# A change to a kernel

A Trainium2 kernel in raw Bass. Each change is traced through the code before it is run; then its result is given, and at the end why.

## The inputs

From the reference program:

~~~python
D_MODEL = 1024
BATCH = 1
SEQ = 512
DEPTH = 2
D_MIX = D_MODEL
RET_HEADS = 8
RET_DK = 64
RET_DV = 64
RET_CHUNK = 128
ROPE_BASE = 10000.0
NSA_HEADS = 8
NSA_KV_HEADS = 2
NSA_GROUP = NSA_HEADS // NSA_KV_HEADS
NSA_DH = 64
CMP_BLOCK = 32
CMP_STRIDE = 16
CMP_HIDDEN = 4 * NSA_DH
SLC_BLOCK = 64
SLC_TOPN = 16
WINDOW = 512
Q_BLOCK = 128
D_FF = 2816
CONV_WIDTH = 3
RMS_EPS = 1e-6
SEL_FORCE = 1e3
NEG_INF = -1e30
IN_SPLITS = (RET_HEADS * RET_DK, RET_HEADS * RET_DK, RET_HEADS * RET_DV, RET_HEADS * RET_DV, NSA_HEADS * NSA_DH, 6 * NSA_KV_HEADS * NSA_DH, 3 * NSA_HEADS)
IN_COLS = 2 * RET_HEADS * RET_DK + 2 * RET_HEADS * RET_DV + NSA_HEADS * NSA_DH + 6 * NSA_KV_HEADS * NSA_DH + 3 * NSA_HEADS
kernel_name = 'hybrid_retnet_nsa_convffn_sandwich'
_drawn_inputs = setup_inputs
def setup_inputs(seed: int = 0) -> dict:
    key = jax.random.key(seed)
    ks = jax.random.split(key, 24)
    nrm = lambda k, shape, s: jax.random.normal(k, shape, jnp.float32) * s
    gain = lambda k: 1.0 + 0.05 * jax.random.normal(k, (DEPTH, D_MODEL), jnp.float32)
    L = CMP_BLOCK * NSA_DH
    return {
        'x': nrm(ks[0], (BATCH, SEQ, D_MODEL), 1.0),
        'ln_mix_pre': gain(ks[1]),
        'ln_mix_post': gain(ks[2]),
        'ln_ffn_pre': gain(ks[3]),
        'ln_ffn_post': gain(ks[4]),
        'w_in': nrm(ks[5], (DEPTH, D_MODEL, IN_COLS), D_MODEL ** -0.5),
        'w_out': nrm(ks[6], (DEPTH, D_MIX, D_MODEL), D_MIX ** -0.5),
        'cmp_k_pos': nrm(ks[7], (DEPTH, CMP_BLOCK, NSA_DH), 0.1),
        'cmp_k_w1': nrm(ks[8], (DEPTH, L, CMP_HIDDEN), L ** -0.5),
        'cmp_k_b1': nrm(ks[9], (DEPTH, CMP_HIDDEN), 0.01),
        'cmp_k_w2': nrm(ks[10], (DEPTH, CMP_HIDDEN, NSA_DH), CMP_HIDDEN ** -0.5),
        'cmp_k_b2': nrm(ks[11], (DEPTH, NSA_DH), 0.01),
        'cmp_v_pos': nrm(ks[12], (DEPTH, CMP_BLOCK, NSA_DH), 0.1),
        'cmp_v_w1': nrm(ks[13], (DEPTH, L, CMP_HIDDEN), L ** -0.5),
        'cmp_v_b1': nrm(ks[14], (DEPTH, CMP_HIDDEN), 0.01),
        'cmp_v_w2': nrm(ks[15], (DEPTH, CMP_HIDDEN, NSA_DH), CMP_HIDDEN ** -0.5),
        'cmp_v_b2': nrm(ks[16], (DEPTH, NSA_DH), 0.01),
        'ffn_w_up': nrm(ks[17], (DEPTH, D_MODEL, 2 * D_FF), D_MODEL ** -0.5),
        'ffn_conv_w': nrm(ks[18], (DEPTH, CONV_WIDTH, 2 * D_FF), CONV_WIDTH ** -0.5),
        'ffn_conv_b': nrm(ks[19], (DEPTH, 2 * D_FF), 0.01),
        'ffn_w_down': nrm(ks[20], (DEPTH, D_FF, D_MODEL), D_FF ** -0.5),
    }
def setup_inputs(seed=0):
    import zlib
    import numpy as np
    out = dict(_drawn_inputs(seed))
    spreads = {}
    factors = {'cmp_k_pos': 6.716,
     'cmp_k_b1': 64.0,
     'cmp_k_b2': 64.0,
     'cmp_v_b1': 8.0,
     'cmp_v_b2': 4.471,
     'ffn_conv_b': 4.197}
    for name, (base, spread) in spreads.items():
        noise = np.random.default_rng([zlib.crc32(name.encode()), seed]).standard_normal(out[name].shape)
        drawn = base * np.exp(spread * noise) if base else spread * noise
        out[name] = jnp.asarray(drawn.astype(out[name].dtype))
    for name, factor in factors.items():
        out[name] = (out[name] * factor).astype(out[name].dtype)
    return out
~~~

## The kernel

This version passes the check below. Parts that the changes do not touch are left out, as marked.

~~~python
from contextlib import ExitStack
import numpy as np
import concourse.bass as bass
from concourse import mybir
F32 = mybir.dt.float32
F32R = mybir.dt.float32r
BF16 = mybir.dt.bfloat16
ACT = mybir.ActivationFunctionType
ALU = mybir.AluOpType
AXX = mybir.AxisListType.X
P = 128
DEPTH, SEQ, D = 2, 512, 1024
T = SEQ // P
# ... lines 14 to 20 left out
HID = 4 * DH
# ... lines 22 to 33 left out
C_T = 0
C_TV = C_T + 16
# ... lines 36 to 49 left out
O_DE = O_BD + P
O_ID = O_DE + 4
O_CA = O_ID + P
O_CM = O_CA + P
O_II = O_CM + T * NCP
NCONST = O_II + P // 2
# ... lines 56 to 69 left out
def build(nc, x_in, wstream, gains, pars, b2v_in, consts, x_out):
    ctx = ExitStack()
    with ctx:
# ... lines 73 to 75 left out
        def sem(name, per_layer, start=0):
            s = ctx.enter_context(nc.semaphore(name))
            sems[name] = (s, per_layer, start)
            return s
        def upto(s, layer, count):
            per, start = next((n, f) for q, n, f in sems.values() if q is s)
            assert count + start > 0, s
            return layer * per + (count + start)
        const = sb("const", [P, NCONST])
# ... lines 85 to 97 left out
        g_all = sb("g_all", [P, 4, D])
# ... lines 99 to 125 left out
        with ExitStack() as mixer:
            qr = sb("qr", [P, T, RH * DK], F32, mixer)
            with ExitStack() as ret:
# ... lines 129 to 141 left out
                with ExitStack() as early:
                    h = sb("h", [P, 2, D], F32, early)
                    junk = sb("junk", [P, D], BF16, early)
# ... lines 145 to 158 left out
            g_hi = sb("g_hi", [P, 2, SEQ], F32R, ffn)
            g_lo = sb("g_lo", [P, 2, SEQ], F32R, ffn)
        bank = ctx.enter_context(nc.psum_tensor("bank", [P, 8, 512], F32))
        cos = const[:, O_COS:O_SIN].rearrange("p (t f) -> p t f", t=T)
        sin = const[:, O_SIN:O_NSIN].rearrange("p (t f) -> p t f", t=T)
        nsin = const[:, O_NSIN:O_DM].rearrange("p (t f) -> p t f", t=T)
        dmask = const[:, O_DM:O_XI].rearrange("p (h c) -> p h c", h=RH)
        xi = const[:, O_XI:O_ZE].rearrange("p (a c) -> p a c", a=4)
        zeta = const[:, O_ZE:O_BD]
        bdiag = const[:, O_BD:O_DE]
        decay = const[:, O_DE:O_ID]
        ident = const[:, O_ID:O_CA]
        fold = const[:, O_II:NCONST]
        r32 = lambda ap: ap.bitcast(F32)
        AHEAD = 8
        raw_loaded = [sem(f"raw_loaded{s}", 0) for s in range(RING)]
        hi_ready = sem("hi_ready", NCH)
        lo_ready = sem("lo_ready", NCH)
# ... lines 177 to 182 stand in the diff
        first_gain = sem("first_gain", 0)
        gains_loaded = sem("gains_loaded", 16)
        par_loaded = sem("par_loaded", 32)
        sq_done = sem("sq_done", 0)
        rstd_step = sem("rstd_step", 0)
        hr_step = sem("hr_step", 8)
        h_ready = sem("h_ready", 16)
        h_turned = sem("h_turned", 16)
        x_copied = sem("x_copied", 0)
        act_h = sem("act_h", 16)
        act_l = sem("act_l", 16)
        x_step = sem("x_step", 0)
        t_done = sem("t_done", 15)
        rot_step = sem("rot_step", 32, start=1)
        rv_ready = sem("rv_ready", 4)
        th_ready = sem("th_ready", 4)
        sg_ready = sem("sg_ready", 4)
        vg_act = sem("vg_act", 8)
# ... lines 201 to 239 left out
        JOBS = []
# ... lines 241 to 243 left out
        heads_through = [G * n + r + count for n, r, count in JOBS]
# ... lines 245 to 294 left out
        E_AT, E_AFTER, last_user, slot, room = [], [], {}, -1, 0
        for n, (i, g, b) in enumerate(UNITS):
            width = P * (i + 1)
            if room < width or 2 * width > SEQ:
                slot, room, after = (slot + 1) % EB, SEQ, last_user.get((slot + 1) % EB)
            E_AT.append((slot, SEQ - room))
            E_AFTER.append(after)
            room -= width
            last_user[slot] = n
        EARLY = 8
        SCORES_AT = dict(zip(range(EARLY, len(JOBS)), [k for k in range(37) if k != 18]))
        for z, at in SCORES_AT.items():
            n = JOBS[z][0]
            assert at >= (last_turn(E_AFTER[n]) if E_AFTER[n] is not None else 0) and at + 4 <= UNIT_ITEMS[n][0], z
        jobs_at = lambda k: [z for z, at in SCORES_AT.items() if at == k]
        pairs_at = lambda k: [(JOBS[z][0], p) for z in jobs_at(k) for p in range(2)
                              if JOBS[z][1] < 2 * p + 2 <= JOBS[z][1] + JOBS[z][2]]
        RS_RET = lambda n: 2 * n
        START, MID, TURN = 0, 1, 2
# ... lines 314 to 324 stand in the diff
        MID_POOL = [("e", 3), ("e", 2), ("e", 1), ("w", 0), ("e", 0), ("w", 1), ("post", 0), ("pre", 0), ("post", 1),
                    ("pre", 1), ("post", 2), ("post", 3), ("pre", 2), ("w", 2), ("w", 3), ("pre", 3)]
        MID_DVE = [("a0", 3), ("a0", 2), ("a0", 1), ("a0", 0), ("a1", 0), ("b", 0), ("h", 0), ("a1", 1), ("b", 1),
                   ("lo", 0), ("h", 1), ("a1", 2), ("b", 2), ("lo", 1), ("a1", 3), ("b", 3), ("h", 2), ("h", 3),
# ... lines 329 to 335 stand in the diff
                    ("h", 1), ("a1", 2), ("b", 2), ("lo", 1), ("a0", 3), ("a1", 3), ("b", 3), ("h", 2), ("h", 3),
                    ("lo", 2), ("lo", 3)]
        END_ACT, END_POOL = pairs("sa", "sb"), pairs("e", "post")
        END_DVE = pairs("a0", "a1", "b")
        ORDER_ACT, ORDER_POOL, ORDER_DVE = {}, {}, {}
        for tau in range(NTAU):
            kind = START if tau == 0 else None if tau == LAST else MID if tau % 2 else TURN
            ORDER_ACT[tau] = {START: START_ACT, MID: MID_ACT, TURN: TURN_ACT, None: END_ACT}[kind]
            ORDER_POOL[tau] = {START: START_POOL, MID: MID_POOL, TURN: TURN_POOL, None: END_POOL}[kind]
            ORDER_DVE[tau] = {START: START_DVE, MID: MID_DVE, TURN: TURN_DVE, None: END_DVE}[kind]
        SQ_AT, RS_AT, XS_AT, XC_AT = {}, {}, {}, {}
        rs = xs = 0
        for tau in range(NTAU):
            for what, t in ORDER_ACT[tau]:
                if what in ("sa", "sb"):
                    SQ_AT[tau, what, t] = len(SQ_AT) + 1
                if what == "sp":
                    SQ_AT[tau, "pa", t] = len(SQ_AT) + 1
                    SQ_AT[tau, "pb", t] = len(SQ_AT) + 1
                if what == "xc":
                    XC_AT[tau, t] = 2 * len(XC_AT) + 2
            for what, t in ORDER_POOL[tau]:
                rs += {"e": 1, "post": 2, "pre": 3, "w": 0}[what]
                RS_AT[tau, what, t] = rs
            for what, t in ORDER_DVE[tau]:
                xs += {"a0": 1, "a1": 1, "b": 2}.get(what, 0)
                XS_AT[tau, what, t] = xs
        sq_col = lambda tau, what, t: slice(4 * T * (tau % 2) + 4 * t + ("sa", "sb", "pa", "pb").index(what),
                                            4 * T * (tau % 2) + 4 * t + ("sa", "sb", "pa", "pb").index(what) + 1)
        rs_col = lambda tau, what, t: slice(2 * T * (tau % 2) + 2 * t + ("post", "pre").index(what),
                                            2 * T * (tau % 2) + 2 * t + ("post", "pre").index(what) + 1)
        FIRST_CHUNK = lambda tau: C_UP if tau % 2 else 0
        FIRST_BANKS = (0, 1, 4, 5)
        TAIL_K = [KF - 4, KF - 3, KF - 2, KF - 1]
        slot_of = lambda layer, c: (layer * NCH + c) % RING
        raw_slot = lambda s: raw[:, s, :]
        def chunk_used(eng, layer, c):
            eng.wait_ge(w_used, layer * NCH + c + 1)
        def tile_done(eng, layer, done, block_no, t, last_chunk):
            if t < T - 1:
                eng.wait_ge(done, upto(done, layer, (T - 1) * block_no + t + 1))
            else:
                chunk_used(eng, layer, last_chunk)
        block = ctx.enter_context(nc.Block())
        @block.sync
        def _(sp):
            def load_x(t):
                sp.dma_start(x[:, t, :], x_in[t * P:(t + 1) * P, :]).then_inc(x_loaded[t], 16)
            def load(layer, c):
                n = layer * NCH + c
# ... lines 386 to 401 stand in the diff
            for l in range(DEPTH):
                if l:
                    sp.wait_ge(x_step, XS_AT[tau_of(TURN, l - 1), "b", T - 1])
                for c in range(RING, C_TV):
                    load(l, c)
                sp.dma_start(par[:], pars[l]).then_inc(par_loaded, 16)
                sp.dma_start(b2v[:], b2v_in[l, 0:1, :].broadcast_to([NCP, DH])).then_inc(par_loaded, 16)
                for c in range(C_TV, C_WO + 6):
                    load(l, c)
                sp.wait_ge(s_done, upto(s_done, l, len(JOBS)))
                sp.dma_start(g_all[:].rearrange("p a d -> p (a d)"),
                             gains[l:l + 1, :].broadcast_to([P, 4 * D])).then_inc(gains_loaded, 16)
                for c in range(C_WO + 6, NCH):
                    load(l, c)
                if l + 1 < DEPTH:
                    for c in range(RING):
                        load(l + 1, c)
            for t in range(T):
                for half in range(2):
                    cols = slice(512 * half, 512 * half + 512)
                    sp.wait_ge(x_step, XS_AT[LAST, "b", t] - 1 + half)
                    sp.dma_start(x_out[t * P:(t + 1) * P, cols], x[:, t, cols]).then_inc(stored, 16)
            sp.wait_ge(stored, 32 * T)
            for s in range(RING):
                sp.wait_ge(raw_loaded[s], 16 * len(range(s, DEPTH * NCH, RING)))
        @block.gpsimd
        def _(pool):
# ... lines 429 to 466 left out
            for l in range(DEPTH):
# ... lines 468 to 478 left out
                def scale(n, p):
                    i = UNITS[n][0]
                    slot, col = E_AT[n]
                    heads = slice(2 * p, 2 * p + 2)
# ... lines 483 to 492 left out
                def out_rest(v):
                    i, g = query_tile(v)
                    dst = (slice(None), slice(4 + 2 * g, 6 + 2 * g), slice(i * P, (i + 1) * P))
# ... lines 496 to 507 left out
                for c in range(C_WO + 6, C_UP):
                    split_lo(l, c)
                norms(l, tau_of(MID, l))
                for c in range(C_UP + QUAD, NCH):
                    split_lo(l, c)
                norms(l + 1, tau_of(TURN, l))
        @block.scalar
        def _(act):
            def hi(layer, c):
                s = slot_of(layer, c)
                act.wait_ge(raw_loaded[s], 16 * ((layer * NCH + c) // RING + 1))
                nc.scalar.activation(w_hi[:, s, :], raw_slot(s), ACT.Copy).then_inc(hi_ready, 1)
            def square(tau, what, t, out, src):
                at = SQ_AT[tau, what, t]
                if at > 1:
                    act.wait_ge(sq_done, at - 1)
                nc.scalar.activation(out, src, ACT.Square, scale=D ** -0.5,
                                     accum_out=sq_sum[:, sq_col(tau, what, t)]).then_inc(sq_done, 1)
            def act_halves(layer, n, t):
                for k2 in range(2):
                    act.wait_ge(h_turned, upto(h_turned, layer, 2 * n + k2 + 1))
                    nc.scalar.activation(act_hi[:, 4 * k2:4 * k2 + 4, t * P:(t + 1) * P],
                                         bank[:, t + 4 * k2, :].rearrange("p (k c) -> p k c", k=4),
                                         ACT.Copy).then_inc(act_h, 1)
            def branch_done(layer, tau, half, t):
                if tau % 2 and half == 0 and t:
                    act.wait_ge(wo_done, upto(wo_done, layer, HALF_0.index(t) + 1))
                elif tau % 2 and half == 0:
                    chunk_used(act, layer, C_WO + 3)
                elif tau % 2:
                    tile_done(act, layer, wo_done, 1, t, C_WO + 7)
                elif t < T - 1:
                    act.wait_ge(dn_done, upto(dn_done, layer, 2 * t + half + 1))
                elif tau == LAST and half == 0:
                    act.wait_ge(dn_done, upto(dn_done, layer, 2 * T - 1))
                else:
                    chunk_used(act, layer, NCH - 1)
            def transition(layer, tau):
                for what, t in ORDER_ACT[tau]:
                    if what == "w":
                        hi(layer + (tau % 2 == 0 and tau > 0), FIRST_CHUNK(tau) + t)
                    if what in ("sa", "sb"):
                        half = ("sa", "sb").index(what)
                        branch_done(layer, tau, half, t)
                        square(tau, what, t, junk[:, 0:512], bank[:, t + 4 * half, :])
                    for half in range(2):
# ... lines 554 to 560 stand in the diff
                                   bank[:, t + 4 * half, :] if tau else x[:, t, cols])
                        if what == "xc":
                            nc.scalar.activation(x[:, t, cols], bank[:, t + 4 * half, :], ACT.Copy)\
                                .then_inc(x_copied, 1)
                    if what == "act":
                        act_halves(tau // 2, 4 * (tau % 2) + t, t)
            act.wait_ge(half_set, 4)
            nc.scalar.activation(warm[:], eps1[:], ACT.Square)
            transition(0, 0)
            for l in range(DEPTH):
                for blk in range(5):
                    for c in range(4 * blk + 4, 4 * blk + 8):
                        hi(l, c)
                    if blk == 2:
                        for t in range(T):
                            tile_done(act, l, t_done, 2, t, 11)
                            nc.scalar.activation(rv[:, t, :], bank[:, 4 + t, :], ACT.Copy).then_inc(rv_ready, 1)
                    if blk == 3:
                        for t in range(T):
                            tile_done(act, l, t_done, 3, t, 15)
# ... lines 581 to 583 left out
                    if blk == 4:
                        for t in range(T):
                            tile_done(act, l, t_done, 4, t, 19)
# ... lines 587 to 651 left out
                def exps(z):
                    n, first, count = JOBS[z]
# ... lines 654 to 658 left out
                    if n >= SB:
                        act.wait_ge(rec_done, upto(rec_done, l, 2 * (n - SB) + (first + count + 1) // 2))
                    for q in range(count):
# ... lines 662 to 712 left out
                transition(l, tau_of(MID, l))
# ... lines 714 to 747 left out
                transition(l, tau_of(TURN, l))
        @block.vector
        def _(dve):
            def minus(out, a, b):
                return nc.vector.tensor_tensor(out, a, b, ALU.subtract)
            def normalise(layer, n, t, tau, gain):
                dve.wait_ge(rstd_step, RS_AT[tau, "pre", t])
                for half in range(2):
                    cols = slice(512 * half, 512 * half + 512)
                    if tau:
                        dve.wait_ge(x_copied, XC_AT[tau, t] - 1 + half)
                    if layer or n >= 2:
                        dve.wait_ge(h_turned, 16 * layer + 2 * n + half - 3)
                    nc.vector.scalar_tensor_tensor(out=h[:, t % 2, cols],
                                                   in0=bank[:, t + 4 * half, :] if tau else x[:, t, cols],
                                                   scalar=rstd[:, rs_col(tau, "pre", t)], in1=gain[:, cols],
                                                   op0=ALU.mult, op1=ALU.mult).then_inc(h_ready, 1)
            def act_rests(layer, n, t):
                for k2 in range(2):
                    dve.wait_ge(act_h, upto(act_h, layer, 2 * n + k2 + 1))
                    minus(act_lo[:, 4 * k2:4 * k2 + 4, t * P:(t + 1) * P],
                          bank[:, t + 4 * k2, :].rearrange("p (k c) -> p k c", k=4),
                          r32(act_hi[:, 4 * k2:4 * k2 + 4, t * P:(t + 1) * P])).then_inc(act_l, 1)
            def transition(tau, post_gain, pre_gain):
                for what, t in ORDER_DVE[tau]:
                    if what in ("a0", "a1"):
                        half = int(what == "a1")
                        dve.wait_ge(sq_done, SQ_AT[tau, ("sa", "sb")[half], t])
                        nc.vector.tensor_tensor(bank[:, t + 4 * half, :], bank[:, t + 4 * half, :],
                                                post_gain[:, 512 * half:512 * half + 512], ALU.mult)\
# ... lines 778 to 784 stand in the diff
                        for half in range(2):
                            cols = slice(512 * half, 512 * half + 512)
                            u = bank[:, t + 4 * half, :]
                            nc.vector.scalar_tensor_tensor(out=x[:, t, cols] if tau == LAST else u, in0=u, scalar=r,
                                                           in1=x[:, t, cols], op0=ALU.mult, op1=ALU.add)\
                                .then_inc(x_step, 1)
                    if what == "h":
                        normalise(tau // 2, 4 * (tau % 2) + t, t, tau, pre_gain)
                    if what == "w":
                        c = FIRST_CHUNK(tau) + t
                        dve.wait_ge(hi_ready, c + 1)
                        minus(w_lo[:, c, :], raw_slot(c), r32(w_hi[:, c, :])).then_inc(lo_ready, 1)
                    if what == "lo":
# ... lines 798 to 809 stand in the diff
                    at = 16 * m + 4 * t
                    src = bank[:, b, :].rearrange("p (h a f) -> p h a f", h=RH, a=2)
                    tmp = rtmp[:].rearrange("p (h a f) -> p h a f", h=RH, a=2)
                    wide = lambda tab: tab[:, t, :].unsqueeze(1).broadcast_to([P, RH, DK // 2])
                    tile_done(dve, l, t_done, m, t, 4 * m + 3)
                    nc.vector.tensor_tensor(
                        dst[:, t, :].rearrange("p (h f) -> p h f", f=DK // 2),
                        bank[:, b, :].rearrange("p (h f) -> p h f", f=DK // 2),
                        cos[:, t, :].unsqueeze(1).broadcast_to([P, 2 * RH, DK // 2]), ALU.mult)\
                        .then_inc(rot_step, 1)
                    dve.wait_ge(rot_step, upto(rot_step, l, at))
                    nc.vector.tensor_tensor(tmp[:, :, 0, :], src[:, :, 1, :], wide(nsin), ALU.mult)\
                        .then_inc(rot_step, 1)
                    nc.vector.tensor_tensor(tmp[:, :, 1, :], src[:, :, 0, :], wide(sin), ALU.mult)\
                        .then_inc(rot_step, 1)
                    dve.wait_ge(rot_step, upto(rot_step, l, at + 3))
                    nc.vector.tensor_tensor(dst[:, t, :], dst[:, t, :], rtmp[:], ALU.add).then_inc(rot_step, 1)
                for t in range(T):
                    rotate(0, qr, t, 4 + t)
# ... lines 829 to 898 left out
                def z_build(s):
# ... lines 900 to 904 left out
                    for half in range(2):
                        rows = slice(half * DH, (half + 1) * DH)
# ... lines 907 to 917 left out
                def keys_rest(f):
                    dve.wait_ge(k_h, upto(k_h, l, 4 * (f - 1)))
                    for g in range(NKV):
                        for half in range(2):
                            rows = slice(half * DH, (half + 1) * DH)
# ... lines 923 to 965 left out
                def maxima(z):
                    n, first, count = JOBS[z]
                    width = P * (UNITS[n][0] + 1)
                    bias = s_bias[:, n % SB, first:first + count]
# ... lines 970 to 972 left out
                    nc.vector.reduce_max(bias, bank[:, S_BANK(z), 0:count * width].rearrange("p (q c) -> p q c", q=count),
# ... lines 974 to 1065 left out
                transition(tau_of(MID, l), g_all[:, 0, :], g_all[:, 1, :])
# ... lines 1067 to 1086 left out
                        nc.vector.tensor_tensor(gff[:, it * 2 + p, :],
                                                cv[:, p, 0, :], cv[:, p, 1, :], ALU.mult).then_inc(g_ready, 1)
                conv_step(0, True)
                for it in range(1, KF // 2 - 1):
                    conv_step(it)
                ff_rest(0)
                ff_rest(1)
                conv_step(KF // 2 - 1)
                for k in range(2, KF):
                    ff_rest(k)
                transition(tau_of(TURN, l), g_all[:, 2, :], g_all[:, 3, :])
        @block.tensor
        def _(pe):
            mm = nc.tensor.matmul
            def arrived(layer, c):
                pe.wait_ge(lo_ready, layer * NCH + c + 1)
            def passes(a, b):
                return ((a[0], b[0]), (a[0], b[1]), (a[1], b[0]))
            def turn_h(layer, n, t):
                for half in range(2):
                    pe.wait_ge(h_ready, upto(h_ready, layer, 2 * n + half + 1))
                    for k in range(4 * half, 4 * half + 4):
# ... lines 1109 to 1117 stand in the diff
                for c, t in order:
                    if (c, t) in turns:
                        turns[c, t]()
                    arrived(layer, first + c)
                    before(c, t)
                    for kk in range(2):
                        k = 2 * c + kk
                        s = slot_of(layer, first + c)
                        cols = slice(kk * width, (kk + 1) * width)
                        rows = (act_hi[:, k, t * P:(t + 1) * P], act_lo[:, k, t * P:(t + 1) * P])
                        w = (w_hi[:, s, cols], w_lo[:, s, cols])
                        for n, (a, b) in enumerate(passes(rows, w)):
                            last = mm(bank[:, b0 + t, 0:width], a, b, start=(k == 0 and n == 0),
                                      stop=(k == KD - 1 and n == 2))
                    if t == T - 1:
                        last.then_inc(w_used, 1)
                    elif c == 3:
                        last.then_inc(done, 1)
            def feature_tile(layer, f, ks):
                c = C_AT["f", f]
                s = slot_of(layer, c)
                arrived(layer, c)
                for k in ks:
                    cols = slice(k * P, (k + 1) * P)
                    for n, (a, v) in enumerate(passes((w_hi[:, s, cols], w_lo[:, s, cols]),
                                                      (act_hi[:, k, :], act_lo[:, k, :]))):
                        last = mm(bank[:, F_BANK[f], :], a, v, start=(k == 0 and n == 0),
# ... lines 1145 to 1162 stand in the diff
                            pe.wait_ge(rot_step, upto(rot_step, l, 4 * t + 3))
                        if blk == 3:
                            pe.wait_ge(rot_step, upto(rot_step, l, 16 + 4 * t + 3))
# ... lines 1166 to 1174 stand in the diff
                def turn_qk(n):
                    pe.wait_ge(sg_ready, upto(sg_ready, l, 4))
                    if n:
# ... lines 1178 to 1183 stand in the diff
                            last = nc.tensor.transpose(bank[:, 2 + m, a * P:(a + 1) * P],
                                                       src[:, n, a * P:(a + 1) * P], ident)
                        last.then_inc(qk_turned, 1)
                def scores(n):
                    pe.wait_ge(qk_copied, upto(qk_copied, l, 2 * n + 2))
                    if n:
                        pe.wait_ge(st_masked, upto(st_masked, l, 2 * n))
                    else:
                        pe.wait_ge(vg_dve, upto(vg_dve, l, 8))
                    for hd in range(RH):
                        rows = slice((hd % 2) * DK, (hd % 2 + 1) * DK)
                        last = mm(bank[:, 4 + hd % 2, (hd // 2) * P:(hd // 2 + 1) * P],
                                  kT[rows, hd // 2, :], qT[rows, hd // 2, :], start=True, stop=True)
                        if hd >= RH - 2:
                            last.then_inc(st_done, 1)
                def ret_out(n):
                    if n:
                        pe.wait_ge(state_step, upto(state_step, l, 3 * n - 2))
                    if n < T - 1:
                        pe.wait_ge(vz_ready, upto(vz_ready, l, n + 1))
                        for a in range(4):
                            last = mm(bank[:, 7, a * P:(a + 1) * P], kr[:, n, a * P:(a + 1) * P],
# ... lines 1206 to 1212 left out
                    for a in range(4):
                        if n:
                            mm(bank[:, 6, a * P:(a + 1) * P], qxT[:, a, :], state[:, a, :], start=True,
                               stop=False, skip_group_check=True)
                        for m in range(2):
                            hd = 2 * a + m
                            last = mm(bank[:, 6, hd * DK:(hd + 1) * DK], stm[:, hd, :],
# ... lines 1220 to 1222 left out
                def first_layer(s, j):
# ... lines 1224 to 1229 left out
                    for kk in range(4):
                        k = 4 * j + kk
                        cols = slice(kk * HID, (kk + 1) * HID)
                        z = zs[:, k].rearrange("p a c -> p (a c)")
                        mm(bank[:, 0, 0:HID], z, w_hi[:, slot_of(l, c), cols], start=(k == 0), stop=False)
                        last = mm(bank[:, 0, 0:HID], z, w_lo[:, slot_of(l, c), cols], start=False, stop=(k == 15))
                    last.then_inc(w_used, 1)
                def turn_hidden(s):
                    pe.wait_ge(hraw_ready, upto(hraw_ready, l, s + 1))
                    for m in range(2):
                        last = mm(bank[:, 0, HID + m * 64:HID + (m + 1) * 64], hraw[:, m * P:(m + 1) * P], fold,
# ... lines 1241 to 1266 left out
                def second_layer():
                    pe.wait_ge(hid_ready, upto(hid_ready, l, 4))
                    w2 = par[:, Q_W2:Q_B2K].rearrange("p (s m d) -> p s m d", s=2, m=2)
                    for m in range(2):
                        last = mm(bank[0:DH, 0, 0:NKV * NCP], w2[:, 0, m, :], hid[:, 0, m, :],
# ... lines 1272 to 1274 left out
                    for g in range(NKV):
                        for m in range(2):
                            last = mm(bank[0:NCP, 5, g * DH:(g + 1) * DH],
# ... lines 1278 to 1280 left out
                def job_scores(z):
                    n, first, count = JOBS[z]
# ... lines 1283 to 1288 left out
                    pe.wait_ge(q_l, upto(q_l, l, 2 * ((G * g + first + count - 1) // 2 + 1)))
                    diagonal = bank[:, S_BANK(z), 0:count * width].rearrange("p (q c) -> p q c", q=count)[:, :, P * i:width]
                    mm(diagonal, ident_b[:], causal_b[:].unsqueeze(1).broadcast_to([P, count, P]), start=True,
                       stop=False, skip_group_check=True)
                    for q in range(count):
                        query = QS[:, G * g + first + q, i * P:(i + 1) * P]
                        dst = bank[:, S_BANK(z), q * width:(q + 1) * width]
                        mm(dst, query, KH[:, 2 * b + g, 0:width], start=False, stop=False, skip_group_check=True)
                        last = mm(dst, query, KL[:, 2 * b + g, 0:width], start=False, stop=True,
                                  skip_group_check=True)
                    last.then_inc(s_done, 1)
                def compressed_scores(g, t):
                    b = CMP_BANK[g]
                    if t == 0:
# ... lines 1303 to 1306 left out
                        mm(bank[:, b, :], ident_b[:], mask.unsqueeze(2).broadcast_to([P, T, G, NCP]),
                           start=True, stop=False, skip_group_check=True)
                    for r in range(G):
                        at = (t * G + r) * NCP
                        q = QS[:, G * g + r, t * P:(t + 1) * P]
                        for m, key in enumerate((KcH, KcL)):
                            last = mm(bank[:, b, at:at + NCP], q, key[:, g * NCP:(g + 1) * NCP],
# ... lines 1314 to 1325 left out
                def wo_half_0(t, c):
# ... lines 1327 to 1334 left out
                    for kk in range(2):
                        k = 2 * c + kk
                        s = slot_of(l, C_WO + c)
                        cols = slice(kk * 512, (kk + 1) * 512)
                        rows = (act_hi[:, k, t * P:(t + 1) * P], act_lo[:, k, t * P:(t + 1) * P])
                        for n, (a, b) in enumerate(passes(rows, (w_hi[:, s, cols], w_lo[:, s, cols]))):
                            last = mm(bank[:, t, :], a, b, start=(k == 0 and n == 0), stop=(k == KD - 1 and n == 2))
# ... lines 1342 to 1375 left out
                def product(k):
# ... lines 1377 to 1394 left out
                    mm(o, w, pt_h[0:rows, k % 2, :], start=first, stop=False)
                    mm(o, w, pt_l[0:rows, k % 2, :], start=False, stop=(k == LAST_OF_V[v])).then_inc(pv_done, 1)
# ... lines 1397 to 1422 left out
                token_block(l, C_WO + 4, 512, 4, wo_done, before, BY_TILE, {(2, 2): turn_mid(0), (2, 3): turn_mid(1)})
                def up_tile(c, first, end, b, ks=range(KD)):
                    s = slot_of(l, C_UP + c)
                    for k in ks:
                        cols = slice(k * P, (k + 1) * P)
                        for n, (a, v) in enumerate(passes((w_hi[:, s, cols], w_lo[:, s, cols]),
                                                          (act_hi[:, k, first:end], act_lo[:, k, first:end]))):
                            last = mm(bank[:, b, first:end], a, v, start=(k == 0 and n == 0),
# ... lines 1431 to 1433 left out
                pe.wait_ge(act_l, upto(act_l, l, 12))
# ... lines 1435 to 1442 left out
                pe.wait_ge(act_l, upto(act_l, l, 16))
# ... lines 1444 to 1450 left out
                def down(k, t, half):
# ... lines 1452 to 1456 left out
                    cols = slice(512 * half, 512 * half + 512)
                    for n, (a, b) in enumerate(passes(rows, (w_hi[:, s, cols], w_lo[:, s, cols]))):
                        last = mm(bank[:, t + 4 * half, :], a, b, start=(k == 0 and n == 0),
# ... lines 1460 to 1491 left out
def _constants():
    f = np.float32
    out = np.zeros((P, NCONST), f)
# ... lines 1495 to 1509 left out
    out[:, O_DE:O_ID] = np.repeat(np.exp(P * log_g).astype(f).reshape(4, 2), DK, axis=1).T
    out[:, O_ID:O_CA] = np.eye(P, dtype=f)
    out[:, O_CA:O_CM] = np.where(np.arange(P)[None, :] <= np.arange(P)[:, None], 0, NEG)
# ... lines 1513 to 1517 left out
def _stream(w_in, w_out, kw1, vw1, w_up, w_down):
# ... lines 1519 to 1526 left out
    for b in range(4):
        token(C_T + 4 * b, w_in[:, :, b * r:(b + 1) * r])
# ... lines 1529 to 1538 left out
    for half in range(2):
# ... lines 1540 to 1557 left out
def kernel(x, ln_mix_pre, ln_mix_post, ln_ffn_pre, ln_ffn_post, w_in, w_out, cmp_k_pos, cmp_k_w1, cmp_k_b1,
# ... lines 1559 to 1568 left out
    arrays = {
        "x_in": a(x).reshape(SEQ, D),
# ... lines 1571 to 1575 left out
        "consts": _constants(),
# ... lines 1577 to 1584 left out
~~~

## The check

Each version is built for the chip and then run in the instruction-level simulator with its race detector on. The run must end, and the outputs must be finite and agree with the reference within bounds. A version can fail by a data race, a semaphore race, a deadlock, NaN or inf, wrong values, a read of memory that it has not written, or a refusal by the build. The simulator fills memory that was never written with NaN and refuses most reads of bytes that still belong to an earlier tile.

## Change 1, to the kernel above

~~~diff
--- before.py
+++ after.py
@@ -177,6 +177,8 @@
         w_used = sem("w_used", NCH)
         x_loaded = [sem(f"x_loaded{t}", 0) for t in range(T)]
         masks_loaded = sem("masks_loaded", 0)
+        ident_loaded = sem("ident_loaded", 0)
+        blank_set = sem("blank_set", 0)
         tables_loaded = sem("tables_loaded", 0)
         const_cast = sem("const_cast", 0)
         half_set = sem("half_set", 0)
@@ -314,11 +316,11 @@
         tau_of = lambda kind, layer: 2 * layer + kind
         LAST = NTAU - 1
         pairs = lambda *whats: [(what, t) for t in range(T) for what in whats]
-        START_ACT = [("sp", 0), ("w", 0), ("act", 0), ("sp", 1), ("w", 1), ("sp", 2), ("act", 1), ("w", 2), ("sp", 3),
-                     ("act", 2), ("w", 3), ("act", 3)]
+        START_ACT = [("sp", 0), ("w", 0), ("act", 0), ("w", 1), ("sp", 1), ("w", 2), ("act", 1), ("sp", 2), ("w", 3),
+                     ("act", 2), ("sp", 3), ("act", 3)]
         START_POOL = [("pre", 0), ("pre", 1), ("pre", 2), ("pre", 3)]
-        START_DVE = [("h", 0), ("w", 0), ("lo", 0), ("h", 1), ("w", 1), ("lo", 1), ("h", 2), ("w", 2), ("lo", 2),
-                     ("h", 3), ("w", 3), ("lo", 3)]
+        START_DVE = [("h", 0), ("w", 0), ("lo", 0), ("w", 1), ("h", 1), ("w", 2), ("lo", 1), ("h", 2), ("w", 3), ("lo", 2),
+                     ("h", 3), ("lo", 3)]
         MID_ACT = [("sa", 3), ("sa", 2), ("sa", 1), ("w", 0), ("sa", 0), ("w", 1), ("sb", 0), ("sp", 0), ("xc", 0),
                    ("sb", 1), ("act", 0), ("sp", 1), ("xc", 1), ("sb", 2), ("act", 1), ("sb", 3), ("sp", 2),
                    ("xc", 2), ("w", 2), ("w", 3), ("act", 2), ("sp", 3), ("xc", 3), ("act", 3)]
@@ -329,7 +331,7 @@
                    ("lo", 2), ("lo", 3)]
         TURN_ACT = [("w", 0), ("sa", 0), ("w", 1), ("sb", 0), ("sa", 1), ("sp", 0), ("xc", 0), ("sb", 1), ("sa", 2),
                     ("act", 0), ("sp", 1), ("xc", 1), ("sb", 2), ("act", 1), ("sa", 3), ("sb", 3),
-                    ("w", 2), ("sp", 2), ("xc", 2), ("w", 3), ("act", 2), ("sp", 3), ("xc", 3), ("act", 3)]
+                    ("w", 2), ("sp", 2), ("xc", 2), ("w", 3), ("sp", 3), ("xc", 3), ("act", 2), ("act", 3)]
         TURN_POOL = [("w", 0), ("e", 0), ("w", 1), ("post", 0), ("e", 1), ("pre", 0), ("post", 1), ("e", 2), ("pre", 1),
                      ("post", 2), ("e", 3), ("post", 3), ("w", 2), ("pre", 2), ("w", 3), ("pre", 3)]
         TURN_DVE = [("a0", 0), ("a1", 0), ("b", 0), ("a0", 1), ("h", 0), ("a1", 1), ("b", 1), ("a0", 2), ("lo", 0),
@@ -386,16 +388,19 @@
                 if n >= RING:
                     sp.wait_ge(w_used, n - RING + 1)
                 sp.dma_start(raw_slot(n % RING), wstream[n]).then_inc(raw_loaded[n % RING], 16)
-            load_x(0)
+            for half in range(2):
+                cols = slice(512 * half, 512 * half + 512)
+                sp.dma_start(x[:, 0, cols], x_in[0:P, cols]).then_inc(x_loaded[0], 16)
+            sp.dma_start(const[:, O_ID:O_CA], consts[:, O_ID:O_CA]).then_inc(ident_loaded, 16)
             sp.dma_start(g_all[:, 3, :], gains[DEPTH:DEPTH + 1, 0:D].broadcast_to([P, D])).then_inc(first_gain, 16)
-            sp.dma_start(const[:, O_ID:NCONST], consts[:, O_ID:NCONST]).then_inc(masks_loaded, 16)
             load(0, 0)
+            load(0, 1)
             load_x(1)
-            load(0, 1)
+            load(0, 2)
             load_x(2)
-            load(0, 2)
+            load(0, 3)
             load_x(3)
-            load(0, 3)
+            sp.dma_start(const[:, O_CA:NCONST], consts[:, O_CA:NCONST]).then_inc(masks_loaded, 16)
             load(0, 4)
             load(0, 5)
             sp.dma_start(const[:, 0:O_ID], consts[:, 0:O_ID]).then_inc(tables_loaded, 16)
@@ -554,7 +559,7 @@
                         cols = slice(512 * half, 512 * half + 512)
                         if what == "sp":
                             if tau == 0:
-                                act.wait_ge(x_loaded[t], 16)
+                                act.wait_ge(x_loaded[t], 16 if t or half == 0 else 32)
                             else:
                                 act.wait_ge(x_step, XS_AT[tau, "b", t] - 1 + half)
                             square(tau, ("pa", "pb")[half], t, junk[:, 0:512],
@@ -778,7 +783,7 @@
                             .then_inc(x_step, 1)
                     if what == "b":
                         if tau == 1:
-                            dve.wait_ge(x_loaded[t], 16)
+                            dve.wait_ge(x_loaded[t], 16 if t else 32)
                         dve.wait_ge(x_step, max(XS_AT[tau, "a0", t], XS_AT[tau, "a1", t]))
                         dve.wait_ge(rstd_step, RS_AT[tau, "post", t])
                         r = rstd[:, rs_col(tau, "post", t)]
@@ -798,12 +803,14 @@
                         act_rests(tau // 2, 4 * (tau % 2) + t, t)
             dve.sem_inc(cv_step, AHEAD)
             dve.sem_inc(rot_step, 1)
+            nc.vector.memset(junk[:, 512:1024], 0.0).then_inc(blank_set, 1)
+            dve.wait_ge(first_gain, 16)
+            transition(0, None, g_all[:, 3, :])
+            dve.wait_ge(ident_loaded, 16)
             dve.wait_ge(masks_loaded, 16)
             nc.vector.tensor_copy(ident_b[:], ident).then_inc(const_cast, 1)
             nc.vector.tensor_copy(causal_b[:], const[:, O_CA:O_CM]).then_inc(const_cast, 1)
             nc.vector.tensor_copy(cmask_b[:], const[:, O_CM:O_II]).then_inc(const_cast, 1)
-            dve.wait_ge(first_gain, 16)
-            transition(0, None, g_all[:, 3, :])
             for l in range(DEPTH):
                 dve.wait_ge(tables_loaded, 16)
                 def rotate(m, dst, t, b):
@@ -1109,9 +1116,14 @@
                         last = nc.tensor.transpose(bank[:, t + 4 * half, (k % 4) * P:(k % 4 + 1) * P],
                                                    h[:, t % 2, k * P:(k + 1) * P], ident)
                     last.then_inc(h_turned, 1)
+            def run_blank(count):
+                for _ in range(count):
+                    mm(bank[:, 7, :], junk[:, 512:512 + P], junk[:, 512:1024], start=True, stop=True)
             BY_CHUNK = [(c, t) for c in range(4) for t in range(T)]
-            AT_START = [(0, 0), (1, 0), (0, 1), (1, 1), (2, 0), (2, 1), (3, 0), (3, 1), (0, 2), (1, 2), (2, 2), (3, 2),
+            AT_START = [(0, 0), (1, 0), (2, 0), (0, 1), (1, 1), (2, 1), (3, 0), (3, 1), (0, 2), (1, 2), (2, 2), (3, 2),
                         (0, 3), (1, 3), (2, 3), (3, 3)]
+            AT_TURN = [(0, 0), (0, 1), (1, 0), (1, 1), (2, 0), (2, 1), (3, 0), (3, 1), (0, 2), (1, 2), (0, 3), (1, 3),
+                       (2, 2), (2, 3), (3, 2), (3, 3)]
             BY_TILE = [(c, t) for t in range(T) for c in range(4)]
             BY_PAIR = [(c, t) for p in range(2) for c in range(4) for t in (2 * p, 2 * p + 1)]
             def token_block(layer, first, width, b0, done, before, order=BY_CHUNK, turns={}):
@@ -1145,18 +1157,20 @@
                                   stop=(k == KD - 1 and n == 2))
                 if k == KD - 1:
                     last.then_inc(w_used, 1)
-            pe.wait_ge(masks_loaded, 16)
-            pe.wait_ge(const_cast, 3)
+            pe.wait_ge(blank_set, 1)
+            run_blank(16)
+            pe.wait_ge(ident_loaded, 16)
             for l in range(DEPTH):
                 turn_first = lambda t: (lambda: turn_h(l, t, t))
                 if l == 0:
                     turn_h(l, 0, 0)
+                    run_blank(6)
                 def before_t(blk):
                     def f(c, t):
+                        if blk == 0 and c in (0, 2):
+                            pe.wait_ge(act_l, upto(act_l, l, 2 * t + 1 + c // 2))
                         if c:
                             return
-                        if blk == 0:
-                            pe.wait_ge(act_l, upto(act_l, l, 2 * t + 2))
                         if blk == 1:
                             pe.wait_ge(act_l, upto(act_l, l, 8))
                         if blk == 2:
@@ -1166,9 +1180,9 @@
                         if blk == 4:
                             pe.wait_ge(rv_ready, upto(rv_ready, l, t + 1))
                     return f
-                token_block(l, C_T, 512, 4, t_done, before_t(0), BY_PAIR if l else AT_START,
-                            {(2, 0): turn_first(2), (3, 0): turn_first(3)} if l else
-                            {(0, 1): turn_first(1), (2, 1): turn_first(2), (3, 1): turn_first(3)})
+                token_block(l, C_T, 512, 4, t_done, before_t(0), AT_TURN if l else AT_START,
+                            {(3, 0): turn_first(2), (0, 2): turn_first(3)} if l else
+                            {(2, 0): turn_first(1), (3, 0): turn_first(2), (1, 2): turn_first(3)})
                 for blk in range(1, 4):
                     token_block(l, C_T + 4 * blk, 512, 4 if blk % 2 == 0 else 0, t_done, before_t(blk))
                 token_block(l, C_TV, NTV, 4, t_done, before_t(4))
@@ -1178,6 +1192,8 @@
                         pe.wait_ge(qk_copied, upto(qk_copied, l, 2 * n))
                         pe.wait_ge(qx_ready, upto(qx_ready, l, n))
                     else:
+                        pe.wait_ge(const_cast, 3)
+                        pe.wait_ge(masks_loaded, 16)
                         pe.wait_ge(rot_step, upto(rot_step, l, 32))
                     for m, src in ((0, qr), (1, kr)):
                         for a in range(4):
~~~

### Trace

1. The hunks, in order.
- Semaphores `ident_loaded` and `blank_set` are added.
- `START_ACT` and `START_DVE` are reordered: the "w" items move ahead of some "sp" and "h" items.
- `TURN_ACT` moves ("act", 2) behind ("xc", 3).
- SP: x tile 0 is loaded as two column halves, both on `x_loaded[0]`. `const` is split into `O_ID:O_CA` (`ident_loaded`) and `O_CA:NCONST` (`masks_loaded`). The chunk loads are interleaved differently.
- ACT "sp": waits 16 for half 0 of tile 0, 32 for half 1.
- DVE "b" at tau 1: waits 32 for tile 0.
- DVE start: memset of `junk[:, 512:1024]`; `transition(0, ...)` is moved ahead of the bf16 casts.
- PE: `run_blank` into bank 7, and new orders `AT_START` and `AT_TURN`.
- PE start: waits `blank_set` and `ident_loaded`; the `masks_loaded` and `const_cast` waits leave this place.
- `before_t(0)`: waits `act_l` at c = 0 and at c = 2, one half each.
- New turn positions in block 0.
- `turn_qk(0)`: takes over the `const_cast` and `masks_loaded` waits.

2. Blank matmuls. `nc.vector.memset(junk[:, 512:1024], 0.0).then_inc(blank_set, 1)` writes 512 bf16 columns. PE waits `blank_set` 1, then reads `junk[:, 512:512 + P]` (128 columns) and `junk[:, 512:1024]` (512 columns). The operands are bf16 from SBUF, and the output is 512 fp32 columns, which is exactly one bank. Does ACT overwrite them? The start squares write `junk[:, 0:512]`, which is disjoint. Bank 7 is next written by PE itself, in tile 3's turn, and matmuls complete in program order. Closed by `pe.wait_ge(blank_set, 1)` and the disjoint columns.

3. Start order on ACT and Pool. `SQ_AT` is rebuilt from the list. Tile 0's squares are still 1 and 2, tile 1's 3 and 4, and the Pool order is unchanged. "w" counts c = 0, 1, 2, 3 on both ACT and DVE, so `hi_ready >= c + 1` still names the right chunk. DVE runs h0, w0, lo0, w1, h1, w2, lo1, h2. h2 waits `h_turned` 2·2+0−3 = 1 and then 2, which tile 0's turn gives. h3 waits 3 and 4, which tile 1's turn gives.

Could this cycle with PE? PE turns tile 1 at (2,0), after (0,0) and (1,0). These need `lo_ready` 2 (w1, ahead of lo1) and `act_l` 1 (lo0). Reaching (2,0) calls the turn before `arrived`, and it needs h1, which comes after w1. Tile 2's turn at (3,0) follows (0,1), (1,1) and (2,1), which need lo1 and `lo_ready` 3; w2 precedes lo1. Tile 3's turn at (1,2) needs h3; ahead of it DVE has w3 and lo2, and lo2 needs only tile 2's turn. No cycle shows.

4. Layer 1 order. `AT_TURN` turns tile 2 at (3,0) and tile 3 at (0,2). For each tile the c order is 0, 1, 2, 3, and each c reaches t = 3 last, so `w_used` still counts chunks in order. For t < 3, `c == 3` gives `t_done` in the order t = 0, 1, 2. `TURN_ACT` puts xc3 before act2. xc3 depends on the DVE "b" of tile 3 rather than on `act` of tile 2. Part of `TURN_DVE` is printed, ending with "b", 3 before "h", 2, so "b", 3 does not wait for act2. No fault shows.

5. Constants. `ident` occupies `O_ID:O_CA`. PE waits `ident_loaded` before `turn_h`, and DVE waits both `ident_loaded` and `masks_loaded` before the three casts. `causal_b`, `ident_b` and `cmask_b` are read in scores that stand after `turn_qk(0)`, where PE now waits `const_cast` 3. `fold` lies past `O_CA` and is covered by `masks_loaded` there. Closed by the two waits in `turn_qk`.

6. Tile 0's load. `sp.dma_start(x[:, 0, cols], x_in[0:P, cols]).then_inc(x_loaded[0], 16)` runs twice, with no wait between the two. The full value is 32. ACT's first square waits `16 if t or half == 0 else 32`, that is 16, and then reads `x[:, 0, 0:512]`. Which increments can make up that 16?

The Trainium skill (DMA: Bandwidth & Descriptors) says a DMA's increment comes as separate +1 writes from up to 16 engines that finish independently. It also says that with two DMAs in flight on one semaphore a wait can pass before the first has fully landed. Here 15 engines of half 0 plus one early engine of half 1 meet 16. Same-queue issue does not help, since that page denies completion order. Nothing else orders the first square behind half 0: the preceding ACT items are the `half_set` wait and the warm-up square. The suspicion stands: the wait at 16 can be met by different increments, and the read of half 0 is then unordered with its DMA. The waits at 32 (half 1, and DVE's "b") are sound.

7. DVE's h0 reads `x[:, 0, cols]` after `rstd_step`. That count follows the Pool "pre" of tile 0, which needs both squares ("pa" and "pb"), and so the wait of 32. Closed.

8. `before_t(0)`. Block 0 is `token_block(l, C_T, 512, 4, ...)`, writing `bank[:, b0 + t, 0:width]`, that is bank 4 + t. `turn_h` puts half 1 of h into `bank[:, t + 4 * half, ...]`, for t = 0 bank 4.

The old wait, `2 * t + 2` at c = 0, held PE until `act_rests` had read both halves. The new one at c = 0 is `2 * t + 1 + 0` = 1. `act_l` 1 comes after k2 = 0, which read bank 0. At that moment DVE goes on to k2 = 1 and reads bank 4: `bank[:, t + 4 * k2, :]`.

Does another wait hold (0,0)? `arrived(0, 0)` wants `lo_ready` 1, from w0, which DVE issues before lo0. `run_blank(6)` only delays PE, and it runs while ACT and DVE are still working. So PE can write bank 4, start=True, over values still to be read by DVE, and possibly by ACT's second half. The operand side is sound (c = 0, 1 use k = 0..3; c = 2 waits for the second half), but the bank side is not. The same holds for tile 1 on bank 5 and tile 3 on bank 7, and in layer 1. This is a second fault: a PSUM data race, with lost values of act_hi or act_lo.

9. Weighing. Two faults stand. The `x_loaded[0]` wait of 16 is met at the first "sp" item, before any transpose. The missing order is there on every schedule, although which bytes are stale depends on timing. The bank 4 race comes later, at the first matmul of block 0, and is also unordered on every schedule. The earlier of the two is a wait that two outstanding DMAs' increments can meet, so a semaphore race is the forecast. Should the detector accept increments of two DMAs of one queue as ordered, the PSUM data race of step 8 follows.

Verdict before the run: it fails with a semaphore race (chance of passing: 4 in 100).

### Result

The version failed with a semaphore race.

~~~text
SemaphoreRace: Activation (I-1624) waits for semaphore $109 x_loaded0 >= 16, which can be met by SP (I-52) (incremented it to 16) and also by SP (I-53) (incremented it to 32): on hardware the wait may pass after either.
~~~

## Trying a fix

Step 6 found it: I-52 and I-53 are the two half loads on x_loaded0, and I-1624 is the square waiting for 16. Each half needs its own semaphore. Step 8's bank race, still hidden, is mended too: `before_t(0)` must wait `2 * t + 2` at c = 0.

~~~diff
--- before.py
+++ after.py
@@ -176,5 +176,5 @@
         lo_ready = sem("lo_ready", NCH)
         w_used = sem("w_used", NCH)
-        x_loaded = [sem(f"x_loaded{t}", 0) for t in range(T)]
+        x_loaded = [sem(f"x_loaded{t}", 0) for t in range(T + 1)]
         masks_loaded = sem("masks_loaded", 0)
         ident_loaded = sem("ident_loaded", 0)
@@ -391,5 +391,5 @@
             for half in range(2):
                 cols = slice(512 * half, 512 * half + 512)
-                sp.dma_start(x[:, 0, cols], x_in[0:P, cols]).then_inc(x_loaded[0], 16)
+                sp.dma_start(x[:, 0, cols], x_in[0:P, cols]).then_inc(x_loaded[0 if half else T], 16)
             sp.dma_start(const[:, O_ID:O_CA], consts[:, O_ID:O_CA]).then_inc(ident_loaded, 16)
             sp.dma_start(g_all[:, 3, :], gains[DEPTH:DEPTH + 1, 0:D].broadcast_to([P, D])).then_inc(first_gain, 16)
@@ -560,5 +560,5 @@
                         if what == "sp":
                             if tau == 0:
-                                act.wait_ge(x_loaded[t], 16 if t or half == 0 else 32)
+                                act.wait_ge(x_loaded[t if t or half else T], 16)
                             else:
                                 act.wait_ge(x_step, XS_AT[tau, "b", t] - 1 + half)
@@ -784,5 +784,7 @@
                     if what == "b":
                         if tau == 1:
-                            dve.wait_ge(x_loaded[t], 16 if t else 32)
+                            dve.wait_ge(x_loaded[t], 16)
+                            if t == 0:
+                                dve.wait_ge(x_loaded[T], 16)
                         dve.wait_ge(x_step, max(XS_AT[tau, "a0", t], XS_AT[tau, "a1", t]))
                         dve.wait_ge(rstd_step, RS_AT[tau, "post", t])
@@ -1168,6 +1170,6 @@
                 def before_t(blk):
                     def f(c, t):
-                        if blk == 0 and c in (0, 2):
-                            pe.wait_ge(act_l, upto(act_l, l, 2 * t + 1 + c // 2))
+                        if blk == 0 and c == 0:
+                            pe.wait_ge(act_l, upto(act_l, l, 2 * t + 2))
                         if c:
                             return
~~~

Each half load now has a semaphore that no other DMA raises, so 16 means that half has landed. The full `act_l` count frees bank 4 + t before its first matmul. Both `act_l` increments come from one `act_rests` call, after a turn already issued, so the longer wait closes no cycle. One semaphore is added. The remaining risk is in left-out lines that the new orders or moved constant waits may affect. Chance of passing: 83 in 100.

The patched version passed the check.

The run reported no race, in the simulator and not on a chip. Separate semaphores are one cure and not the only one: waiting for 32 ahead of the first square would also remove the reported race. It did not test the hunks alone, so the bank hunk's need rests on the code. The patch cures the reported fault and keeps the split load. It gives up one part of the change: block 0 again waits for both halves of `act_l` at c = 0, so chunks 0 and 1 no longer overlap a tile's second `act_rests` read.

## Why change 1 failed

The rule that decides the case is that a full count names one DMA only if every other DMA that raises the same semaphore and may be in flight is ordered after that DMA's increments or after the wait. The message applies it, and the Trainium skill's page on DMA agrees. The second increment would be safe if it were ordered after the wait or after the first load's increments; here it is neither. Before the change one DMA per tile fed the semaphore, and 16 was its full count.

A chip would be exposed too: the square could read columns of `x[:, 0, 0:512]` that have not landed, giving a wrong sum of squares for tile 0. The skill records stale reads from this pattern on trn2; for this kernel it is not run.

The trace in hindsight. The forecast was right. Step 6 decided it, with the pair of loads and the wait that the message names.

Step 8's bank race is in no result: the failing run reported the semaphore race alone, and the patched version removes the bank race. The code supports it for layer 0: `act_l` 1 releases (0,0) into bank 4 while `act_rests` still has bank 4 to read. With `2 * t + 2` at c = 0 both reads come first. In layer 1 step 8 holds for tiles 1 to 3 but not for tile 0: `AT_TURN` has no turn of tile 1, so that turn comes ahead of block 0, in lines left out, and it waits for ("h", 1), which `TURN_DVE` puts behind ("lo", 0).

The clause in step 8 "and possibly by ACT's second half" holds: DVE waits `act_h` 1, then 2, but `act_l` 1 needs only `act_h` 1, so ACT's read of bank 4 is open too.

Step 4 is false where it says that only part of `TURN_DVE` is printed: its first line stands in the diff and its last two in the kernel. The order it draws from the list, "b", 3 before "h", 2, is right.

To carry over. When two or more DMAs raise one semaphore, check every wait for less than the sum: unless something orders the DMAs that the wait does not count behind the completion of those it counts or behind the wait, increments of either can meet it.
